# A change to a kernel

A Trainium2 kernel in Tile for eight cores. Each change is traced through the code before it is run; then its result is given, and at the end why.

## The inputs

From the reference program:

~~~python
D_MODEL = 1024
BATCH = 1
SEQ = 1024
DEPTH = 1
PLE_DIM = 256
D_MIX = D_MODEL
GDN_HEADS = 4
GDN_DK = 128
GDN_DV = 128
GDN_QK_W = GDN_HEADS * GDN_DK
GDN_V_W = GDN_HEADS * GDN_DV
GDN_CONV = 4
GDN_CHUNK = 64
CONF_CH = D_MIX - GDN_V_W
CONF_WIDTH = 31
N_GROUPS = 8
EXPERTS_PER_GROUP = 8
N_EXPERTS = N_GROUPS * EXPERTS_PER_GROUP
TOP_K = 2
D_EXPERT = 256
MOE_BLOCK = 128
EPS = 1e-6
IN_COLS = 2 * GDN_QK_W + 2 * GDN_V_W + 2 * GDN_HEADS + 2 * CONF_CH
kernel_name = 'hybrid_gdn_conformer_hmoe_block'
_drawn_inputs = setup_float32
def setup_float32(seed: int = 0) -> dict:
    key = jax.random.key(0)
    ks = jax.random.split(key, 24)
    f32 = jnp.float32
    def nrm(k, shape, scale):
        return jax.random.normal(k, shape, f32) * scale
    def gain(k, shape):
        return 1.0 + 0.05 * jax.random.normal(k, shape, f32)
    dt = jnp.exp(jax.random.uniform(ks[5], (DEPTH, GDN_HEADS), f32, np.log(1e-3), np.log(1e-1)))
    return {
        'x': nrm(ks[0], (BATCH, SEQ, D_MODEL), 1.0),
        'p': nrm(ks[1], (DEPTH, BATCH, SEQ, PLE_DIM), 1.0),
        'g_mix': gain(ks[2], (DEPTH, D_MODEL)),
        'w_in': nrm(ks[3], (DEPTH, D_MODEL, IN_COLS), D_MODEL ** -0.5),
        'w_conv_qkv': nrm(ks[4], (DEPTH, GDN_CONV, 2 * GDN_QK_W + GDN_V_W), GDN_CONV ** -0.5),
        'a_log': jnp.log(jax.random.uniform(ks[6], (DEPTH, GDN_HEADS), f32, 1.0, 16.0)),
        'dt_bias': dt + jnp.log(-jnp.expm1(-dt)),
        'g_gdn_out': gain(ks[7], (DEPTH, GDN_DV)),
        'b_glu': nrm(ks[8], (DEPTH, 2 * CONF_CH), 0.02),
        'w_conv_dw': nrm(ks[9], (DEPTH, CONF_WIDTH, CONF_CH), CONF_WIDTH ** -0.5),
        'b_conv_dw': nrm(ks[10], (DEPTH, CONF_CH), 0.02),
        'ln_conv_g': gain(ks[11], (DEPTH, CONF_CH)),
        'ln_conv_b': nrm(ks[12], (DEPTH, CONF_CH), 0.02),
        'w_out': nrm(ks[13], (DEPTH, D_MIX, D_MODEL), D_MIX ** -0.5),
        'g_moe': gain(ks[14], (DEPTH, D_MODEL)),
        'w_group_router': nrm(ks[15], (DEPTH, D_MODEL, N_GROUPS), D_MODEL ** -0.5),
        'w_expert_router': nrm(ks[16], (DEPTH, D_MODEL, N_EXPERTS), D_MODEL ** -0.5),
        'w_up': nrm(ks[17], (DEPTH, N_EXPERTS, D_MODEL, 2 * D_EXPERT), D_MODEL ** -0.5),
        'w_down': nrm(ks[18], (DEPTH, N_EXPERTS, D_EXPERT, D_MODEL), D_EXPERT ** -0.5),
        'g_ple': gain(ks[19], (DEPTH, D_MODEL)),
        'w_ple_gate': nrm(ks[20], (DEPTH, D_MODEL, D_MODEL), D_MODEL ** -0.5),
        'w_ple_proj': nrm(ks[21], (DEPTH, PLE_DIM, D_MODEL), PLE_DIM ** -0.5),
        'g_final': gain(ks[22], (D_MODEL,)),
    }
def setup_float32(seed=0):
    import zlib
    import numpy as np
    out = dict(_drawn_inputs(seed))
    spreads = {}
    factors = {'b_glu': 3.714, 'ln_conv_b': 4.496, 'g_ple': 6.908}
    for name, (base, spread) in spreads.items():
        noise = np.random.default_rng([zlib.crc32(name.encode()), seed]).standard_normal(out[name].shape)
        drawn = base * np.exp(spread * noise) if base else spread * noise
        out[name] = __import__('jax').numpy.asarray(drawn.astype(out[name].dtype))
    for name, factor in factors.items():
        out[name] = (out[name] * factor).astype(out[name].dtype)
    return out
def setup_inputs():
    return {k: jnp.asarray(v).astype(jnp.bfloat16) for k, v in setup_float32(0).items()}
~~~

## The kernel

This version passes the check below. Parts that the changes do not touch are left out, as marked.

~~~python
import math
import concourse.bass as bass
from concourse import mybir
from concourse.masks import make_identity
from concourse.libnrt import PhysicalAddress, get_dma_mask_from_physical, logical_to_physical_core_id
A = mybir.AluOpType
F = mybir.ActivationFunctionType
X = mybir.AxisListType
f32 = mybir.dt.float32
bf = mybir.dt.bfloat16
u32 = mybir.dt.uint32
ALL = [list(range(8))]
EPS = 1e-6
# ... lines 14 to 20 left out
def kernel(tc, ins, outs):
    nc = tc.nc
    out = outs[0]
    V, S, G, T = nc.vector, nc.scalar, nc.gpsimd, nc.tensor
# ... lines 25 to 30 left out
    vhd = V.snap(vpid // 2)
# ... lines 32 to 34 left out
    with P0c as P0, PSc as PS:
        def ps(tag="ps"):
            return PS.tile([128, 512], f32, name=tag, tag=tag, bufs=5 if tag == "ps" else 3)
        def psb(tag="ps"):
            return PS.tile([128, 1024], bf, name=tag + "b", tag=tag, bufs=5 if tag == "ps" else 3)
        def a2a(o, i, pat="R P S F -> S P R F", rep=False):
            with tc.collective(replica_groups=ALL, shared_outs=[o], sems=1) as cc:
                (recv,) = cc.sems
                if rep:
                    inc = cc.remote_dma_broadcast_einops(o, i, remote_sem=recv, repeat=pat)
                else:
                    inc = cc.remote_dma_broadcast_einops(o, i, remote_sem=recv, rearrange=pat)
                cc.wait_inc(recv, inc, acquire=[o])
# ... lines 48 to 51 left out
        gmr = t("gmr", [128, 1024])
        xo = t("xo", [128, 1024])
        po = t("po", [128, 256])
        mixc = t("mixc", [128, 8, 64])
        mixg = t("mixg", [128, 8, 64])
        ident = t("ident", [128, 128])
        vT = t("vT", [128, 24], f32)
# ... lines 59 to 66 left out
        phalf = t("phalf", [128, 8], f32)
        ones = t("ones", [128, 128])
# ... lines 69 to 71 left out
        P1 = P1c.__enter__()
        q1 = lambda n, s, d=bf: P1.tile(s, d, name=n)
        f2 = lambda n: P1.tile([128, 512], f32, name=n, tag="f2", bufs=4)
        PEc = tc.sbuf_pool(name="pe", bufs=1, side="right")
        PE_ = PEc.__enter__()
        qe = lambda n, s, d=bf: PE_.tile(s, d, name=n)
# ... lines 78 to 80 left out
        wi = qe("wi", [128, 6, 8, 128])
        wba = qe("wba", [128, 8, 8])
        vA = qe("vA", [20, 128])
        vB = qe("vB", [32, 128])
        vC = qe("vC", [32, 128])
        G.memset(vC[:], 0.0)
        al4 = q1("al4", [128, 4])
        dt4 = q1("dt4", [128, 4])
# ... lines 89 to 95 left out
        S.dma_start(out=vA[0:8, :], in_=ins["g_mix"][0].rearrange("(k p) -> k p", p=128))
        for i in range(4):
            nc.sync.dma_start(out=xm[:, i, :], in_=x[bass.ds(j * 512 + 128 * i, 128), :])
        S.dma_start(out=wba[:], in_=wik[:, :, 2048:2056])
        S.dma_start(out=al4[:], in_=ins["a_log"][:, :].broadcast_to([128, 4]))
        S.dma_start(out=dt4[:], in_=ins["dt_bias"][:, :].broadcast_to([128, 4]))
# ... lines 102 to 128 left out
        def ldu(e):
            nc.sync.dma_start(out=wu[:, e], in_=wup[bass.ds(pid * 64 + 8 * e, 8)].rearrange("k p c -> p k c"))
# ... lines 131 to 135 left out
        sel4 = q1("sel4", [128, 64])
# ... lines 137 to 148 left out
        jcol = q1("jcol", [128, 1], f32)
# ... lines 150 to 152 left out
        gA = qe("gA", [128, 20], f32)
        pv = psb("pf")
        T.transpose(pv[:, 0:8], vA[0:8, :], ident[0:8, 0:8])
        V.tensor_copy(gA[:, 0:8], pv[:, 0:8])
        n1 = qe("n1", [128, 8, 544])
# ... lines 158 to 173 left out
        pba = ps("pf")
# ... lines 175 to 177 left out
        rs = q1("rs", [128, 8], f32)
# ... lines 179 to 187 left out
        R = qe("R", [128, 544], f32)
        pR = ps("pf")
        for i in range(4):
            T.matmul(pR[:, 128 * i : 128 * i + 128], lhsT=onef[:], rhs=dR[:, i, :], start=True, stop=True)
        pRh = ps("pf")
        T.matmul(pRh[:, 0:32], lhsT=onef[0:32, :], rhs=dRh[:], start=True, stop=True)
        S.activation(R[:, 32:544], pR[:], F.Copy)
        S.activation(R[:, 0:32], pRh[:, 0:32], F.Copy)
        tri = q1("tri", [128, 128], f32)
        G.memset(tri[:], 1.0)
        t3 = tri[:].rearrange("p (b c) -> p b c", b=2)
        sel(t3, [[64, 2], [1, 64]], A.is_ge, 0, -1)
        sel(t3, [[-64, 2], [0, 64]], A.is_ge, 0, 1)
        kst = q1("kst", [128, 128], f32)
        G.memset(kst[:], 1.0)
        sel(kst[:], [[-1, 128]], A.is_gt, 0, 1)
        neg = q1("neg", [128, 128])
        G.memset(neg[:], 0.0)
        n3 = neg[:].rearrange("p (b c) -> p b c", b=2)
        sel(n3, [[64, 2], [1, 64]], A.is_ge, 0, -1, fill=-30000.0)
        sel(n3, [[-64, 2], [0, 64]], A.is_ge, 0, 1, fill=-30000.0)
        sbd = q1("sbd", [128, 128], f32)
        G.memset(sbd[:], 1.0)
        s3 = sbd[:].rearrange("p (b c) -> p b c", b=2)
        sel(s3, [[-64, 2], [-1, 64]], A.is_gt, 0, 1)
        sel(s3, [[64, 2], [0, 64]], A.is_ge, 63, -1)
        hsel = q1("hsel", [128, 2, 128], f32)
# ... lines 215 to 231 stand in the diff
            b = 1 << li
            nb = 128 // (2 * b)
            v = lm[:, li, :].rearrange("p (n h b) -> p n h b", h=2, b=b)[:, :, 1, :]
            G.memset(v, 1.0)
            sel(v, [[-2 * b, nb], [0, b]], A.is_ge, 0, 1)
            sel(v, [[2 * b, nb], [0, b]], A.is_ge, b - 1, -1)
        oc = q1("oc", [128, 128])
        G.memset(oc[:], 1.0 / 512.0)
        o128 = q1("o128", [128, 128])
        G.memset(o128[:], 4.0 / 128.0)
        G.memset(ut[:], 1.0)
        sel(ut[:], [[1, 128]], A.is_gt, 0, -1)
        G.iota(iot[:], pattern=[[1, 64]], base=0, channel_multiplier=0, allow_small_or_imprecise_dtypes=True)
# ... lines 245 to 422 stand in the diff
            nc.sync.dma_start(out=wu[:, e], in_=wup[bass.ds(pid * 64 + 8 * e, 8)].rearrange("k p c -> p k c"))
        def ldd(e):
            nc.sync.dma_start(out=wd[0][:, e], in_=wdn[bass.ds(pid * 16 + 2 * e, 2)].rearrange("k p c -> p k c"))
        def ldue(es, src):
            for e in es:
# ... lines 428 to 440 stand in the diff
        Xf = q1("Xf", [128, 8, 128])
        Xp = q1("Xp", [128, 9, 128])
        Sall = q1("Sall", [128, 8, 128])
        Qd = q1("Qd", [128, 512])
        Qe = q1("Qe", [128, 512])
        Yt = q1("Yt", [128, 512])
        zs = q1("zs", [128, 512])
        Sin = q1("Sin", [128, 128])
        o2 = q1("o2", [128, 512])
        oz = q1("oz", [128, 512])
# ... lines 451 to 463 stand in the diff
                    T.matmul(pU[:, 0:256], lhsT=Um[:, i, :], rhs=vk[:, i, :], start=True, stop=True)
                    if i % 2:
                        S.activation(uw[:, i, :], pU[:, 0:256], F.Copy, scale=br2[:, i : i + 1])
                    else:
                        V.tensor_scalar(uw[:, i, :], pU[:, 0:256], br2[:, i : i + 1], None, A.mult)
            def mk_AT(gp):
                for h in range(2):
                    pA = ps()
                    T.matmul(pA[:, 0:256], lhsT=ident[:], rhs=dg[:, 4 * h + 2 * gp : 4 * h + 2 * gp + 2, :], start=True, stop=False, skip_group_check=True)
                    for m in range(2):
                        i = 2 * gp + m
                        T.matmul(pA[:, 128 * m : 128 * m + 128], lhsT=uw[:, i, 128:256], rhs=kd[:, h, i, :], start=False, stop=(m == 1), skip_group_check=True)
                    dst = AT[:, h, 2 * gp : 2 * gp + 2, :].rearrange("p i c -> p (i c)")
                    if h:
                        V.tensor_copy(dst, pA[:, 0:256])
                    else:
                        S.activation(dst, pA[:, 0:256], F.Copy)
            pcv = ps("pf")
            def taps(lo, hi):
# ... lines 483 to 489 stand in the diff
                pks[n] = ps()
                T.matmul(pks[n][:, 0:128], lhsT=kd[:, h, i, :], rhs=uw[:, i, 0:128], start=True, stop=(n == 0))
            def xfm(n):
# ... lines 493 to 512 stand in the diff
                S.activation(Xp[:, n + 1, :], pks[n][:, 0:128], F.Copy)
# ... lines 514 to 543 stand in the diff
            for i in range(4):
                T.matmul(po_[:, 128 * i : 128 * i + 128], lhsT=uw[:, i, 0:128], rhs=qkT[:, i, :], start=(i == 0), stop=False, skip_group_check=True)
            for n in range(8):
                T.matmul(po_[:, 64 * n : 64 * n + 64], lhsT=Xp[:, n, :], rhs=Qe[:, 64 * n : 64 * n + 64], start=False, stop=False, skip_group_check=True)
# ... lines 548 to 566 stand in the diff
            pS = ps("pf")
            for h in range(4):
                T.matmul(pS[:, 0:128], lhsT=oc[:], rhs=mc[:, 128 * h : 128 * h + 128], start=(h == 0), stop=(h == 3))
            for a, src in ((0, mc), (1, c2[:])):
                for h in range(4):
                    T.matmul(pS[:, 128 + a : 129 + a], lhsT=src[:, 128 * h : 128 * h + 128], rhs=oc[:, 0:1], start=(h == 0), stop=(h == 3))
            lt_ = P1.tile([128, 512], f32, name="lt", tag="fz", bufs=3)
# ... lines 574 to 577 left out
            V.tensor_tensor(v1, lt_[:, 129:130], v1, A.subtract)
            V.tensor_scalar(v1, v1, 0.0, EPS, A.max, A.add)
            G.tensor_tensor(v1, v1, mhalf[:, 0:1], A.pow)
            dl = lt_[:, 256:384]
            V.tensor_scalar(dl, ident[:], v1, None, A.mult)
            cnb_ = P1.tile([128, 512], f32, name="cnb", tag="fz", bufs=3)
            cnb = cnb_[:].rearrange("p (i c) -> p i c", i=4)
            pS2 = ps("pf")
            T.matmul(pS2[:, 0:128], lhsT=onef[:], rhs=dl, start=True, stop=True)
            cn_ = P1.tile([128, 512], f32, name="cn", tag="fz", bufs=3)
            cn = cn_[:].rearrange("p (i c) -> p i c", i=4)
            V.tensor_tensor(cn, mc.rearrange("p (h c) -> p h c", h=4), mu.unsqueeze(1).broadcast_to([128, 4, 128]), A.subtract)
            for h in range(4):
                V.tensor_scalar(cn[:, h, :], cn[:, h, :], vT[:, 16 + h : 17 + h], None, A.mult)
            V.tensor_tensor(cn, cn, pS2[:, 0:128].unsqueeze(1).broadcast_to([128, 4, 128]), A.mult)
            tl_ = P1.tile([128, 512], f32, name="tl", tag="f2", bufs=4)
            tl = tl_[:].rearrange("p (i c) -> p i c", i=4)
            yc = q1("yc", [128, 4, 128])
            for h in range(4):
                S.activation(tl[:, h, :], cn[:, h, :], F.Tanh, bias=vT[:, 20 + h : 21 + h])
                V.tensor_scalar(cnb[:, h, :], cn[:, h, :], vT[:, 20 + h : 21 + h], None, A.add)
            for h in range(4):
                V.scalar_tensor_tensor(yc[:, h, :], tl[:, h, :], 1.0, cnb[:, h, :], A.add, A.mult)
        exc.__exit__(None, None, None)
        PEc.__exit__(None, None, None)
        PWc = tc.sbuf_pool(name="pw", bufs=1, side="right", reuse_waits="tile")
# ... lines 604 to 611 stand in the diff
        for k in range(2):
            T.transpose(ptp[:, 128 * k : 128 * k + 128], po[:, 128 * k : 128 * k + 128], ident[:])
        if True:
            V.tensor_copy(pT[:].rearrange("p a b -> p (a b)"), ptp[:, 0:256])
        for n in range(2):
# ... lines 617 to 619 left out
            if True:
                S.activation(pph[:, 512 * n : 512 * n + 512], pz2[:], F.Copy, scale=0.5)
        phs = [ps("pf"), ps("pf")]
        for n in range(2):
            T.matmul(phs[n][:], lhsT=ident[:], rhs=xo[:, 512 * n : 512 * n + 512], start=True, stop=False)
        for n in range(2):
            for h in range(4):
                T.matmul(phs[n][:], lhsT=mixg[:, 2 * h : 2 * h + 2, :], rhs=wo[:, h, 512 * n : 512 * n + 512], start=False, stop=False)
# ... lines 628 to 631 left out
        with tc.sbuf_pool(name="p2", bufs=1, reuse_waits="tile") as P2:
            q2_ = lambda n, s, d=bf: P2.tile(s, d, name=n)
            st = q2_("st", [128, 24], f32)
            jk = q2_("jk", [128, 512])
            hb = P2.tile([128, 1024], bf, name="hb", tag="hb")
# ... lines 637 to 706 left out
            with tc.collective(replica_groups=ALL, shared_outs=[r[:] for r in Xr], sems=4) as cc:
                incs = []
                for q in range(4):
# ... lines 710 to 723 left out
                    incs.append(cc.remote_dma_broadcast_einops(Xr[q][:].rearrange("p r k f -> p r (k f)"), Xs[:].rearrange("p r k f -> p r (k f)"), remote_sem=cc.sems[q], rearrange="R P S F -> S P R F"))
                for q in range(4):
                    cc.wait_inc(cc.sems[q], incs[q], acquire=[Xr[q][:]])
# ... lines 727 to 733 left out
            pc2 = [ps("pf"), ps("pf")]
            Yps, Yrs, acts = {}, {}, {}
            def up(e):
                xq, io = Xr[e // 2], (e % 2) * 16
                pu = ps()
# ... lines 739 to 747 left out
            def down(e):
                pc, ee = divmod(e, 2)
                if ee == 0:
                    Yps[pc] = P2.tile([128, 2, 1024], bf, name="Yp", tag="xs", bufs=4)
                    Yrs[pc] = P2.tile([128, 2, 1024], bf, name="Yr", tag="yr", bufs=3)
# ... lines 753 to 777 left out
            def overflow():
                nmax = nc.values_load(cmi[0:1, 0:1], min_val=0, max_val=256)
                with tc.If(nmax > CAP):
# ... lines 781 to 789 left out
                    li = q2_("li", [128, 17], mybir.dt.int32)
# ... lines 791 to 831 left out
                pct = ps("pf")
# ... lines 833 to 862 left out
            pwm2 = ps("pf")
# ... lines 864 to 892 left out
            pwm3 = ps("pf")
# ... lines 894 to 915 left out
            with tc.collective(replica_groups=ALL, shared_outs=[o[:] for o in oa], sems=4) as cc:
# ... lines 917 to 919 left out
                for arm in tc.SwitchCoreId([mybir.EngineType.Pool]):
# ... lines 921 to 924 left out
                    for n in range(4):
                        cc.remote_dma(
                            oa[n][:, rank, :], of[:, 256 * n : 256 * n + 256],
                            remote_sem=cc.sems[n], pid=d0.pnc, routing_id=d0.rid, dma_engine_mask=masks[rank],
                        )
                    if rank == 0:
                        for n in range(4):
                            cc.wait_inc(cc.sems[n], sum(m.bit_count() for m in masks), acquire=[oa[n][:]])
# ... lines 933 to 939 left out
~~~

## The check

Each version is built for the chip and then run in the instruction-level simulator with its race detector on. The run must end, and the outputs must be finite and agree with the reference within bounds. A version can fail by a data race, a semaphore race, a deadlock, NaN or inf, wrong values, a read of memory that it has not written, or a refusal by the build. The simulator fills memory that was never written with NaN and refuses most reads of bytes that still belong to an earlier tile. Tile gives a tile its slot at its first write; tiles of one tag take their slots in the order in which the code first writes them, while other ready work may be reordered; a deadlock over slots is found when the kernel is built. The race detector takes semaphore waits and drains, with what follows from them, as order. Queue order serves between TensorE's matmuls and transposes, except in the row-tile case below; on another engine it does not order a compute instruction's write after an earlier compute instruction's read, whatever the distance. It also counts as data races, when nothing orders them, two engines on one PSUM bank and 32-partition quadrant, reads included; two matmuls from different row tiles of one tiling mode into one bank and quadrant; and two Pool instructions in which different Q7 cores both read or both write the same 16 partitions, the cores being counted from each operand's start partition. A wait on an engine's compute instruction covers its earlier compute instructions. Most reads of SBUF or PSUM bytes last written under another tensor's name are refused, padding included.

## Change 1, to the kernel above

~~~diff
--- before.py
+++ after.py
@@ -215,17 +215,6 @@
         G.memset(hsel[:], 0.0)
         G.memset(hsel[0:64, 0, :], 1.0)
         G.memset(hsel[64:128, 1, :], 1.0)
-        pvq = psb("pf")
-        T.transpose(pvq[:, 0:20], vA[0:20, :], ident[0:20, 0:20])
-        V.tensor_copy(gA[:, 8:20], pvq[:, 8:20])
-        dq = qe("dq", [128, 12, 128])
-        for db in (1, 0, 2):
-            G.tensor_tensor(
-                dq[:].rearrange("p (i b) c -> p b i c", b=3)[:, db],
-                ident[:].unsqueeze(1).broadcast_to([128, 4, 128]),
-                gA[:, 8:20].rearrange("p (i b) -> p b i", b=3)[:, db].unsqueeze(2).broadcast_to([128, 4, 128]),
-                A.mult,
-            )
         lm = q1("lm", [128, 6, 128])
         G.memset(lm[:], 0.0)
         for li in range(6):
@@ -245,178 +234,34 @@
         G.iota(iob[:], pattern=[[1, 16]], base=-128, channel_multiplier=0, allow_small_or_imprecise_dtypes=True)
         raw = qe("raw", [128, 3, 544])
         kq = q1("kq", [128, 2, 512])
+        kT, qT = kq[:, 0, :], kq[:, 1, :]
         vt = q1("vt", [128, 512])
-        def proj(b):
-            for hf in (1, 0):
-                c = slice(272 * hf, 272 * hf + 272)
-                pp_ = ps("pf" if b else "ps")
-                for k in range(8):
-                    T.matmul(pp_[:, 0:272], lhsT=wi[:, b, k, :], rhs=n1[:, k, c], start=(k == 0), stop=(k == 7))
-                V.tensor_tensor(raw[:, b, c], pp_[:, 0:272], R[:, c], A.mult)
-        def conv4(b):
-            pc = ps("pf" if b else "ps")
-            db = [1, 0, 2][b]
-            for i in range(4):
-                T.matmul(pc[:], lhsT=dq[:, 3 * i + db, :], rhs=raw[:, b, 29 + i : 29 + i + 512], start=(i == 0), stop=(i == 3))
-            th = f2("th")
-            S.activation(th[:], pc[:], F.Tanh, scale=0.5)
-            dst = vt[:] if b == 2 else kq[:, b, :]
-            V.scalar_tensor_tensor(dst, th[:], 1.0, pc[:], A.add, A.mult)
+        dq = qe("dq", [128, 12, 128])
         ba = q1("ba", [128, 4, 8], f32)
-        ba_i = V.tensor_tensor(ba[:], pba[:, 0:32].rearrange("p (i c) -> p i c", c=8), rs[:, 0:4].unsqueeze(2).broadcast_to([128, 4, 8]), A.mult)
         sc = q1("sc", [128, 64], f32)
         bet, y, ay, g = sc[:, 0:4], sc[:, 4:8], sc[:, 8:12], sc[:, 12:16]
-        S.activation(al4[:], al4[:], F.Exp)
-        V.tensor_copy(bet.unsqueeze(2), ba[:, :, bass.ds(vhd, 1)])
-        with tc.issue_after(ba_i.ins):
-            V.tensor_copy(sc[:, 20:21], dt4[:, bass.ds(vhd, 1)])
-            V.tensor_copy(sc[:, 21:22], al4[:, bass.ds(vhd, 1)])
-        V.tensor_scalar(y.unsqueeze(2), ba[:, :, bass.ds(vhd + 4, 1)], sc[:, 20:21], None, A.add)
-        V.scalar_tensor_tensor(ay, y, -1.0, y, A.mult, A.max)
-        S.activation(ay, ay, F.Exp, scale=-1.0)
-        ln_i = S.activation(ay, ay, F.Ln, bias=1.0)
-        V.scalar_tensor_tensor(g, y, 0.0, ay, A.max, A.add)
-        V.tensor_scalar(g, g, sc[:, 21:22], -1.0, A.mult, A.mult)
+        eg = sc[:, 24:40]
+        sk, br2, sq, ngc = sc[:, 40:44], sc[:, 44:48], sc[:, 48:52], sc[:, 52:56]
         gt_ = f2("gt")
         gt = gt_[:].rearrange("p (i c) -> p i c", i=4)
-        for i in range(4):
-            V.tensor_scalar(gt[:, i, :], tri[:], g[:, i : i + 1], None, A.mult)
-        pg = ps("pf")
-        T.matmul(pg[:, 0:4], lhsT=tri[:], rhs=g, start=True, stop=True)
-        T.matmul(pg[:, 4:8], lhsT=sbd[:], rhs=g, start=True, stop=True)
-        T.matmul(pg[:, 8:12], lhsT=hsel[:, 0, :], rhs=g, start=True, stop=True)
-        T.matmul(pg[:, 12:16], lhsT=hsel[:, 1, :], rhs=g, start=True, stop=True)
-        eg = sc[:, 24:40]
-        S.activation(eg, pg[:, 0:16], F.Exp)
-        proj(0)
-        pD = ps()
-        for i in range(4):
-            T.matmul(pD[:, 128 * i : 128 * i + 128], lhsT=kst[:], rhs=gt[:, i, :], start=True, stop=False)
-            T.matmul(pD[:, 128 * i : 128 * i + 128], lhsT=ident[:], rhs=neg[:], start=False, stop=True)
         Dm = q1("Dm", [128, 512], f32)
-        S.activation(Dm[:], pD[:], F.Exp)
-        with tc.issue_after(ln_i.ins):
-            S.activation(bet, bet, F.Tanh, scale=0.5)
-        V.tensor_scalar(bet, bet, 0.5, 0.5, A.mult, A.add)
-        conv4(0)
-        kT, qT = kq[:, 0, :], kq[:, 1, :]
-        k2 = P1.tile([128, 512], bf, name="k2", tag="kq2")
-        V.tensor_tensor(k2[:], kT, kT, A.mult)
-        pk = ps()
-        for i in range(4):
-            T.matmul(pk[:, i : i + 1], lhsT=k2[:, 128 * i : 128 * i + 128], rhs=ones[:, 0:1], start=True, stop=True)
-        sk, br2, sq, ngc = sc[:, 40:44], sc[:, 44:48], sc[:, 48:52], sc[:, 52:56]
-        V.tensor_scalar(sk, pk[:, 0:4], 4 * EPS, None, A.add)
-        V.reciprocal(br2, sk)
-        V.tensor_tensor(br2, br2, bet, A.mult)
-        G.tensor_tensor(sq, sk, phalf[:, 0:4], A.pow)
-        V.tensor_scalar(ngc, eg[:, 0:4], -1.0, None, A.mult)
+        Dm3 = Dm[:].rearrange("p (i c) -> p i c", i=4)
         LT = q1("LT", [128, 4, 128])
         qkT = q1("qkT", [128, 4, 128])
-        Dm3 = Dm[:].rearrange("p (i c) -> p i c", i=4)
         Tm = q1("Tm", [128, 4, 128])
         Um = q1("Um", [128, 4, 128])
         Mb = q1("Mb", [128, 6, 4, 128])
-        pG = ps()
-        for i in range(4):
-            T.matmul(pG[:, 128 * i : 128 * i + 128], lhsT=kT[:, 128 * i : 128 * i + 128], rhs=kT[:, 128 * i : 128 * i + 128], start=True, stop=True)
-        for i in range(4):
-            V.scalar_tensor_tensor(LT[:, i, :], pG[:, 128 * i : 128 * i + 128], br2[:, i : i + 1], Dm3[:, i, :], A.mult, A.mult)
-        for li in range(6):
-            eng = V if li < 2 else G
-            eng.tensor_tensor(Mb[:, li], LT[:], lm[:, li, :].unsqueeze(1).broadcast_to([128, 4, 128]), A.mult)
-        V.tensor_tensor(Um[:], ident[:].unsqueeze(1).broadcast_to([128, 4, 128]), Mb[:, 0], A.subtract)
-        pt0 = psb()
-        for i in range(4):
-            T.transpose(pt0[:, 128 * i : 128 * i + 128], Um[:, i, :], ident[:])
-        S.activation(Tm[:].rearrange("p i c -> p (i c)"), pt0[:, 0:512], F.Copy)
         nP = q1("nP", [128, 4, 128])
-        for li in range(1, 6):
-            for gp in range(2):
-                r = slice(2 * gp, 2 * gp + 2)
-                pP = ps()
-                for ii in range(2):
-                    i = 2 * gp + ii
-                    T.matmul(pP[:, 128 * ii : 128 * ii + 128], lhsT=Mb[:, li, i, :], rhs=Tm[:, i, :], start=True, stop=True)
-                S.activation(nP[:, r, :].rearrange("p i c -> p (i c)"), pP[:, 0:256], F.Copy, scale=-1.0)
-                if li < 5:
-                    pT_ = ps()
-                    for ii in range(2):
-                        i = 2 * gp + ii
-                        o_ = pT_[:, 128 * ii : 128 * ii + 128]
-                        T.matmul(o_, lhsT=ident[:], rhs=Tm[:, i, :], start=True, stop=False)
-                        T.matmul(o_, lhsT=Um[:, i, :], rhs=nP[:, i, :], start=False, stop=True)
-                pX = ps()
-                for ii in range(2):
-                    i = 2 * gp + ii
-                    T.matmul(pX[:, 128 * ii : 128 * ii + 128], lhsT=nP[:, i, :], rhs=Um[:, i, :], start=True, stop=True)
-                if li < 5:
-                    S.activation(Tm[:, r, :].rearrange("p i c -> p (i c)"), pT_[:, 0:256], F.Copy)
-                V.tensor_tensor(Um[:, r, :], pX[:, 0:256].rearrange("p (i c) -> p i c", i=2), Um[:, r, :], A.add)
         vk = q1("vk", [128, 4, 256])
         kd = q1("kd", [128, 2, 4, 128])
+        dg = q1("dg", [128, 8, 128])
+        vB2 = qe("vB2", [128, 4], f32)
+        vCT = qe("vCT", [128, 32], f32)
+        bcv, ggo, bu, bgh = vB2[:, 0:1], vB2[:, 1:2], vB2[:, 2:3], vB2[:, 3:4]
+        u = qe("u", [128, 544])
         G.memset(kd[64:128, 0], 0.0)
         G.memset(kd[0:64, 1], 0.0)
-        ptk = psb("pf")
-        for i in range(4):
-            T.transpose(ptk[:, 128 * i : 128 * i + 128], kT[:, 128 * i : 128 * i + 128], ident[:])
-        k4 = ptk[:, 0:512].rearrange("p (i c) -> p i c", i=4)
-        for h in range(2):
-            rr = slice(64 * h, 64 * h + 64)
-            V.tensor_tensor(kd[rr, h], k4[rr], eg[rr, 4:8].unsqueeze(2).broadcast_to([64, 4, 128]), A.mult)
-        V.tensor_tensor(vk[:, :, 128:256], k4, ngc.unsqueeze(2).broadcast_to([128, 4, 128]), A.mult)
-        proj(2)
-        conv4(2)
-        ptv = psb("pf")
-        for i in range(4):
-            T.transpose(ptv[:, 128 * i : 128 * i + 128], vt[:, 128 * i : 128 * i + 128], ident[:])
-        for i in range(4):
-            S.activation(vk[:, i, 0:128], ptv[:, 128 * i : 128 * i + 128], F.Copy, scale=sq[:, i : i + 1])
-        dg = q1("dg", [128, 8, 128])
-        G.tensor_tensor(dg[:], ident[:].unsqueeze(1).broadcast_to([128, 8, 128]), eg[:, 8:16].unsqueeze(2).broadcast_to([128, 8, 128]), A.mult)
-        pvb = psb("pf")
-        vB2 = qe("vB2", [128, 4], f32)
-        T.transpose(pvb[:, 0:28], vB[0:28, :], ident[0:28, 0:28])
-        T.transpose(pvb[:, 64:96], vC[:], ident[0:32, 0:32])
-        V.tensor_copy(vT[:], pvb[:, 0:24])
-        V.tensor_copy(vB2[:], pvb[:, 24:28])
-        vCT = qe("vCT", [128, 32], f32)
-        V.tensor_copy(vCT[:], pvb[:, 64:96])
-        V.tensor_scalar(vT[:, 16:24], vT[:, 16:24], 0.5, None, A.mult)
-        V.tensor_scalar(vB2[:, 3:4], vB2[:, 3:4], 0.5, None, A.mult)
-        bcv, ggo, bu, bgh = vB2[:, 0:1], vB2[:, 1:2], vB2[:, 2:3], vB2[:, 3:4]
-        dwu = PE_.tile([128, 4096], bf, name="dwu", tag="xmdw")
-        dw2 = dwu[:, 0:2048].rearrange("p (b g c) -> p b g c", b=2, g=16)
-        u2 = dwu[:, 2048:3136].rearrange("p (b t) -> p b t", b=2)
-        for hf in range(2):
-            G.tensor_tensor(
-                dwu[:, 1024 * hf : 1024 * hf + 1024].rearrange("p (a c) -> p a c", a=16),
-                sel4[:].unsqueeze(1).broadcast_to([128, 16, 64]),
-                vCT[:, 16 * hf : 16 * hf + 16].unsqueeze(2).broadcast_to([128, 16, 64]),
-                A.mult,
-            )
-        G.memset(u2[64:128, :, 543:544], 0.0)
         fz = lambda n: P1.tile([128, 512], f32, name=n, tag="fz", bufs=3)
-        u = qe("u", [128, 544])
-        for hf in range(2):
-            c = slice(272 * hf, 272 * hf + 272)
-            pgt = ps("pf")
-            for k in range(8):
-                T.matmul(pgt[:, 0:272], lhsT=wi[:, 4, k, :], rhs=n1[:, k, c], start=(k == 0), stop=(k == 7))
-            tg = fz("tg")
-            V.tensor_tensor(tg[:, 0:272], pgt[:, 0:272], R[:, c], A.mult)
-            S.activation(tg[:, 0:272], tg[:, 0:272], F.Tanh, scale=0.5, bias=bgh)
-            pu = ps("pf")
-            for k in range(8):
-                T.matmul(pu[:, 0:272], lhsT=wi[:, 3, k, :], rhs=n1[:, k, c], start=(k == 0), stop=(k == 7))
-            tu = fz("tu")
-            V.tensor_tensor(tu[:, 0:272], pu[:, 0:272], R[:, c], A.mult)
-            V.tensor_scalar(tu[:, 0:272], tu[:, 0:272], bu, None, A.add)
-            V.scalar_tensor_tensor(u[:, c], tg[:, 0:272], 1.0, tu[:, 0:272], A.add, A.mult)
-        V.tensor_scalar(u[:, 0:32], u[:, 0:32], jcol[:], None, A.mult)
-        for b in range(2):
-            V.tensor_copy(u2[0:64, b, 2:544], u[64 * b : 64 * b + 64, 2:544])
-            V.tensor_copy(u2[64:128, b, 2:543], u[64 * b : 64 * b + 64, 3:544])
         wu = t("wu", [128, 8, 8, 512])
         wd = [None]
         def ldu(e):
@@ -428,13 +273,9 @@
                 G.tensor_copy(wu[0:1, e, 0, 0:1], src)
             for e in es:
                 ldu(e)
-        V.tensor_copy(gmr[0:1, 0:1], u[0:1, 543:544])
+        ldu(0)
         nc.sync.dma_start(out=gmr[:], in_=ins["g_moe"][:, :].broadcast_to([128, 1024]))
-        ldue([0, 1], u[0:1, 543:544])
-        dE = P1.tile([128, 4, 128], bf, name="dE", tag="kq2")
-        G.tensor_tensor(dE[:], ident[:].unsqueeze(1).broadcast_to([128, 4, 128]), eg[:, 0:4].unsqueeze(2).broadcast_to([128, 4, 128]), A.mult)
-        proj(1)
-        conv4(1)
+        ldu(1)
         cT = q1("cT", [128, 8, 64])
         uw = q1("uw", [128, 4, 256])
         AT = q1("AT", [128, 2, 4, 128])
@@ -451,13 +292,240 @@
         frb = q1("frb", [128, 512])
         V.tensor_copy(Xf[:, 0, :], ident[:])
         V.memset(Xp[:, 0, :], 0.0)
-        q2 = P1.tile([128, 512], bf, name="q2", tag="kq2")
-        G.tensor_tensor(q2[:], qT, qT, A.mult)
         e128 = q1("e128", [128, 128])
         V.memset(e128[:], 16.0 * 128.0 * EPS)
         exc = tc.collective(replica_groups=ALL, shared_outs=[Sall[:], mixc[:], mixg[:]], sems=3)
         cc = exc.__enter__()
         with tc.manual_schedule(engines={mybir.EngineType.PE, mybir.EngineType.DVE, mybir.EngineType.Activation}):
+            class Fill:
+                def __init__(self, items):
+                    self.items, self.pos = items, 0
+                def take(self, n):
+                    while self.pos < len(self.items):
+                        kind, fn = self.items[self.pos]
+                        if kind and n <= 0:
+                            return
+                        n -= kind
+                        fn()
+                        self.pos += 1
+            def mm8(b, hf, tile):
+                c = slice(272 * hf, 272 * hf + 272)
+                def one(k):
+                    if k == 0:
+                        tile[0] = ps("pf" if b else "ps")
+                    T.matmul(tile[0][:, 0:272], lhsT=wi[:, b, k, :], rhs=n1[:, k, c], start=(k == 0), stop=(k == 7))
+                return [(1, lambda k=k: one(k)) for k in range(8)]
+            def rawev(b, hf, tile):
+                c = slice(272 * hf, 272 * hf + 272)
+                return lambda: V.tensor_tensor(raw[:, b, c], tile[0][:, 0:272], R[:, c], A.mult)
+            pcs = {}
+            def conv4m(b, i):
+                if i == 0:
+                    pcs[b] = ps("pf" if b else "ps")
+                db = [1, 0, 2][b]
+                T.matmul(pcs[b][:], lhsT=dq[:, 3 * i + db, :], rhs=raw[:, b, 29 + i : 29 + i + 512], start=(i == 0), stop=(i == 3))
+            ths = {}
+            def conv4t(b):
+                ths[b] = f2("th")
+                S.activation(ths[b][:], pcs[b][:], F.Tanh, scale=0.5)
+            def conv4v(b):
+                dst = vt[:] if b == 2 else kq[:, b, :]
+                V.scalar_tensor_tensor(dst, ths[b][:], 1.0, pcs[b][:], A.add, A.mult)
+            pvq = psb("pf")
+            T.transpose(pvq[:, 0:20], vA[0:20, :], ident[0:20, 0:20])
+            V.tensor_tensor(ba[:], pba[:, 0:32].rearrange("p (i c) -> p i c", c=8), rs[:, 0:4].unsqueeze(2).broadcast_to([128, 4, 8]), A.mult)
+            V.tensor_copy(gA[:, 8:20], pvq[:, 8:20])
+            for db in (1, 0, 2):
+                G.tensor_tensor(
+                    dq[:].rearrange("p (i b) c -> p b i c", b=3)[:, db],
+                    ident[:].unsqueeze(1).broadcast_to([128, 4, 128]),
+                    gA[:, 8:20].rearrange("p (i b) -> p b i", b=3)[:, db].unsqueeze(2).broadcast_to([128, 4, 128]),
+                    A.mult,
+                )
+            S.activation(al4[:], al4[:], F.Exp)
+            V.tensor_copy(sc[:, 20:21], dt4[:, bass.ds(vhd, 1)])
+            V.tensor_scalar(y.unsqueeze(2), ba[:, :, bass.ds(vhd + 4, 1)], sc[:, 20:21], None, A.add)
+            V.scalar_tensor_tensor(ay, y, -1.0, y, A.mult, A.max)
+            S.activation(ay, ay, F.Exp, scale=-1.0)
+            S.activation(ay, ay, F.Ln, bias=1.0)
+            V.tensor_copy(bet.unsqueeze(2), ba[:, :, bass.ds(vhd, 1)])
+            V.tensor_copy(sc[:, 21:22], al4[:, bass.ds(vhd, 1)])
+            tk = [[None], [None]]
+            for kind, fn in mm8(0, 1, tk[1]):
+                fn()
+            V.scalar_tensor_tensor(g, y, 0.0, ay, A.max, A.add)
+            V.tensor_scalar(g, g, sc[:, 21:22], -1.0, A.mult, A.mult)
+            rawev(0, 1, tk[1])()
+            for kind, fn in mm8(0, 0, tk[0]):
+                fn()
+            S.activation(bet, bet, F.Tanh, scale=0.5)
+            for i in range(4):
+                V.tensor_scalar(gt[:, i, :], tri[:], g[:, i : i + 1], None, A.mult)
+            rawev(0, 0, tk[0])()
+            tv = [[None], [None]]
+            FL1 = Fill(mm8(2, 1, tv[1]) + mm8(2, 0, tv[0]))
+            FL1.take(3)
+            for i in range(4):
+                conv4m(0, i)
+            conv4t(0)
+            V.tensor_scalar(bet, bet, 0.5, 0.5, A.mult, A.add)
+            pD = ps()
+            for i in range(4):
+                T.matmul(pD[:, 128 * i : 128 * i + 128], lhsT=kst[:], rhs=gt[:, i, :], start=True, stop=False)
+                T.matmul(pD[:, 128 * i : 128 * i + 128], lhsT=ident[:], rhs=neg[:], start=False, stop=True)
+            conv4v(0)
+            S.activation(Dm[:], pD[:], F.Exp)
+            k2 = P1.tile([128, 512], bf, name="k2", tag="kq2")
+            V.tensor_tensor(k2[:], kT, kT, A.mult)
+            pG = ps()
+            for i in range(4):
+                T.matmul(pG[:, 128 * i : 128 * i + 128], lhsT=kT[:, 128 * i : 128 * i + 128], rhs=kT[:, 128 * i : 128 * i + 128], start=True, stop=True)
+            ptk = psb("pf")
+            for i in range(4):
+                T.transpose(ptk[:, 128 * i : 128 * i + 128], kT[:, 128 * i : 128 * i + 128], ident[:])
+            k4 = ptk[:, 0:512].rearrange("p (i c) -> p i c", i=4)
+            pk = ps()
+            for i in range(4):
+                T.matmul(pk[:, i : i + 1], lhsT=k2[:, 128 * i : 128 * i + 128], rhs=ones[:, 0:1], start=True, stop=True)
+            pg = ps()
+            T.matmul(pg[:, 0:4], lhsT=tri[:], rhs=g, start=True, stop=True)
+            T.matmul(pg[:, 4:8], lhsT=sbd[:], rhs=g, start=True, stop=True)
+            T.matmul(pg[:, 8:12], lhsT=hsel[:, 0, :], rhs=g, start=True, stop=True)
+            T.matmul(pg[:, 12:16], lhsT=hsel[:, 1, :], rhs=g, start=True, stop=True)
+            S.activation(eg, pg[:, 0:16], F.Exp)
+            V.tensor_scalar(sk, pk[:, 0:4], 4 * EPS, None, A.add)
+            V.reciprocal(br2, sk)
+            V.tensor_tensor(br2, br2, bet, A.mult)
+            G.tensor_tensor(sq, sk, phalf[:, 0:4], A.pow)
+            pt0 = [None, None]
+            for gp in range(2):
+                r = slice(2 * gp, 2 * gp + 2)
+                for i in (2 * gp, 2 * gp + 1):
+                    V.scalar_tensor_tensor(LT[:, i, :], pG[:, 128 * i : 128 * i + 128], br2[:, i : i + 1], Dm3[:, i, :], A.mult, A.mult)
+                lmb = lambda li: lm[:, li, :].unsqueeze(1).broadcast_to([128, 2, 128])
+                V.tensor_tensor(Mb[:, 0, r], LT[:, r], lmb(0), A.mult)
+                V.tensor_tensor(Um[:, r], ident[:].unsqueeze(1).broadcast_to([128, 2, 128]), Mb[:, 0, r], A.subtract)
+                V.tensor_tensor(Mb[:, 1, r], LT[:, r], lmb(1), A.mult)
+                FL1.take(5 if gp else 4)
+                pt0[gp] = psb()
+                for i in (2 * gp, 2 * gp + 1):
+                    T.transpose(pt0[gp][:, 128 * (i % 2) : 128 * (i % 2) + 128], Um[:, i, :], ident[:])
+                S.activation(Tm[:, r].rearrange("p i c -> p (i c)"), pt0[gp][:, 0:256], F.Copy)
+            for li in range(2, 6):
+                G.tensor_tensor(Mb[:, li], LT[:], lm[:, li, :].unsqueeze(1).broadcast_to([128, 4, 128]), A.mult)
+            G.tensor_tensor(dg[:], ident[:].unsqueeze(1).broadcast_to([128, 8, 128]), eg[:, 8:16].unsqueeze(2).broadcast_to([128, 8, 128]), A.mult)
+            dE = P1.tile([128, 4, 128], bf, name="dE", tag="kq2")
+            G.tensor_tensor(dE[:], ident[:].unsqueeze(1).broadcast_to([128, 4, 128]), eg[:, 0:4].unsqueeze(2).broadcast_to([128, 4, 128]), A.mult)
+            V.tensor_scalar(ngc, eg[:, 0:4], -1.0, None, A.mult)
+            FL1.take(99)
+            rawev(2, 1, tv[1])()
+            rawev(2, 0, tv[0])()
+            tq_ = [[None], [None]]
+            FL2 = Fill(mm8(1, 1, tq_[1]) + mm8(1, 0, tq_[0]))
+            def vkk(i):
+                S.activation(vk[:, i, 128:256], k4[:, i, :], F.Copy, scale=ngc[:, i : i + 1])
+            def vkv(i):
+                S.activation(vk[:, i, 0:128], ptv[:, 128 * i : 128 * i + 128], F.Copy, scale=sq[:, i : i + 1])
+            def kd1(i):
+                S.activation(kd[64:128, 1, i, :], k4[64:128, i, :], F.Copy, scale=eg[64:128, 4 + i : 5 + i])
+            for li in range(1, 6):
+                pPs, pTs, pXs = {}, {}, {}
+                for gp in range(2):
+                    r = slice(2 * gp, 2 * gp + 2)
+                    pPs[gp] = ps()
+                    for ii in range(2):
+                        i = 2 * gp + ii
+                        T.matmul(pPs[gp][:, 128 * ii : 128 * ii + 128], lhsT=Mb[:, li, i, :], rhs=Tm[:, i, :], start=True, stop=True)
+                    S.activation(nP[:, r, :].rearrange("p i c -> p (i c)"), pPs[gp][:, 0:256], F.Copy, scale=-1.0)
+                if li in (3, 4, 5):
+                    FL2.take(1 if li < 5 else 2)
+                if li < 5:
+                    for gp in range(2):
+                        pTs[gp] = ps()
+                        for ii in range(2):
+                            T.matmul(pTs[gp][:, 128 * ii : 128 * ii + 128], lhsT=ident[:], rhs=Tm[:, 2 * gp + ii, :], start=(ii == 0), stop=False, skip_group_check=True)
+                for gp in range(2):
+                    r = slice(2 * gp, 2 * gp + 2)
+                    if li < 5:
+                        for ii in range(2):
+                            i = 2 * gp + ii
+                            T.matmul(pTs[gp][:, 128 * ii : 128 * ii + 128], lhsT=Um[:, i, :], rhs=nP[:, i, :], start=False, stop=(ii == 1), skip_group_check=True)
+                    pXs[gp] = ps()
+                    for ii in range(2):
+                        i = 2 * gp + ii
+                        T.matmul(pXs[gp][:, 128 * ii : 128 * ii + 128], lhsT=nP[:, i, :], rhs=Um[:, i, :], start=True, stop=True)
+                    if li < 5:
+                        S.activation(Tm[:, r, :].rearrange("p i c -> p (i c)"), pTs[gp][:, 0:256], F.Copy)
+                    V.tensor_tensor(Um[:, r, :], pXs[gp][:, 0:256].rearrange("p (i c) -> p i c", i=2), Um[:, r, :], A.add)
+                if li == 1:
+                    conv4m(2, 0)
+                    conv4m(2, 1)
+                    vkk(0)
+                    vkk(1)
+                    V.tensor_tensor(kd[0:64, 0], k4[0:64], eg[0:64, 4:8].unsqueeze(2).broadcast_to([64, 4, 128]), A.mult)
+                if li == 2:
+                    conv4m(2, 2)
+                    conv4m(2, 3)
+                    vkk(2)
+                    conv4t(2)
+                    vkk(3)
+                    conv4v(2)
+                if li == 3:
+                    FL2.take(3)
+                    kd1(0)
+                    kd1(1)
+                    pvb = psb("pf")
+                    T.transpose(pvb[:, 0:28], vB[0:28, :], ident[0:28, 0:28])
+                    T.transpose(pvb[:, 64:96], vC[:], ident[0:32, 0:32])
+                    V.tensor_copy(vT[:], pvb[:, 0:24])
+                    V.tensor_copy(vB2[:], pvb[:, 24:28])
+                    V.tensor_copy(vCT[:], pvb[:, 64:96])
+                    V.tensor_scalar(vT[:, 16:24], vT[:, 16:24], 0.5, None, A.mult)
+                    V.tensor_scalar(vB2[:, 3:4], vB2[:, 3:4], 0.5, None, A.mult)
+                if li == 4:
+                    ptv = psb("pf")
+                    for i in range(4):
+                        T.transpose(ptv[:, 128 * i : 128 * i + 128], vt[:, 128 * i : 128 * i + 128], ident[:])
+                    FL2.take(2)
+                    kd1(2)
+                    kd1(3)
+                    vkv(0)
+                    rawev(1, 1, tq_[1])() if FL2.pos >= 8 else None
+                if li == 5:
+                    vkv(1)
+                    vkv(2)
+                    vkv(3)
+            FL2.take(8 - FL2.pos)
+            rawev(1, 1, tq_[1])() if FL2.pos == 8 else None
+            dwu = PE_.tile([128, 4096], bf, name="dwu", tag="xmdw")
+            dw2 = dwu[:, 0:2048].rearrange("p (b g c) -> p b g c", b=2, g=16)
+            u2 = dwu[:, 2048:3136].rearrange("p (b t) -> p b t", b=2)
+            for hf in range(2):
+                G.tensor_tensor(
+                    dwu[:, 1024 * hf : 1024 * hf + 1024].rearrange("p (a c) -> p a c", a=16),
+                    sel4[:].unsqueeze(1).broadcast_to([128, 16, 64]),
+                    vCT[:, 16 * hf : 16 * hf + 16].unsqueeze(2).broadcast_to([128, 16, 64]),
+                    A.mult,
+                )
+            G.memset(u2[64:128, :, 543:544], 0.0)
+            tg = {}
+            def gev(hf):
+                c = slice(272 * hf, 272 * hf + 272)
+                tg[hf] = fz("tg")
+                V.tensor_tensor(tg[hf][:, 0:272], tgt[hf][0][:, 0:272], R[:, c], A.mult)
+                S.activation(tg[hf][:, 0:272], tg[hf][:, 0:272], F.Tanh, scale=0.5, bias=bgh)
+            def uev(hf):
+                c = slice(272 * hf, 272 * hf + 272)
+                tu = fz("tu")
+                V.tensor_tensor(tu[:, 0:272], tut[hf][0][:, 0:272], R[:, c], A.mult)
+                S.activation(tu[:, 0:272], tu[:, 0:272], F.Identity, bias=bu)
+                V.scalar_tensor_tensor(u[:, c], tg[hf][:, 0:272], 1.0, tu[:, 0:272], A.add, A.mult)
+            tgt, tut = [[None], [None]], [[None], [None]]
+            g1, u1, g0, u0 = mm8(4, 1, tgt[1]), mm8(3, 1, tut[1]), mm8(4, 0, tgt[0]), mm8(3, 0, tut[0])
+            FL3 = Fill(
+                g1 + u1[:3] + [(0, lambda: gev(1))] + u1[3:] + g0[:3] + [(0, lambda: uev(1))] + g0[3:]
+                + u0[:3] + [(0, lambda: gev(0))] + u0[3:]
+            )
             def mk_uw(gp):
                 for i in (2 * gp, 2 * gp + 1):
                     pU = ps()
@@ -483,7 +551,6 @@
                 for g_ in range(lo, hi):
                     for b in range(2):
                         T.matmul(pcv[64 * b : 64 * b + 64, :], lhsT=dw2[:, b, g_, :], rhs=u2[:, b, 2 + 2 * g_ : 514 + 2 * g_], start=(g_ == 0), stop=(g_ == 15), tile_position=(0, 64 * b))
-            TAP = [5, 5, 5, 10, 10, 16, 16, 16]
             pks = {}
             def kdm(n):
                 i, h = n // 2, n % 2
@@ -493,20 +560,23 @@
                 i, h = n // 2, n % 2
                 pX1 = ps()
                 T.matmul(pX1[:, 0:128], lhsT=AT[:, h, i, :], rhs=Xf[:, n, :], start=True, stop=True)
-                V.tensor_copy(Xf[:, n + 1, :], pX1[:, 0:128])
+                S.activation(Xf[:, n + 1, :], pX1[:, 0:128], F.Copy)
             mk_uw(0)
+            FL2.take(3)
             mk_uw(1)
-            pGq = ps("pf")
-            for i in range(4):
-                T.matmul(pGq[:, 128 * i : 128 * i + 128], lhsT=kT[:, 128 * i : 128 * i + 128], rhs=qT[:, 128 * i : 128 * i + 128], start=True, stop=True)
-            pE = ps("pf")
-            T.matmul(pE[:], lhsT=ones[:], rhs=dE[:].rearrange("p i c -> p (i c)"), start=True, stop=True)
+            FL2.take(99)
+            rawev(1, 0, tq_[0])()
             kdm(0)
             S.activation(Xp[:, 1, :], pks[0][:, 0:128], F.Copy)
             mk_AT(0)
+            FL3.take(2)
             mk_AT(1)
             kdm(1)
-            taps(0, 5)
+            for i in range(4):
+                conv4m(1, i)
+            conv4t(1)
+            conv4v(1)
+            q2 = P1.tile([128, 512], bf, name="q2", tag="kq2")
             for n in range(1, 8):
                 i, h = n // 2, n % 2
                 T.matmul(pks[n][:, 0:128], lhsT=AT[:, h, i, :], rhs=Xp[:, n, :], start=False, stop=True)
@@ -514,30 +584,38 @@
                 if n < 7:
                     kdm(n + 1)
                 xfm(n - 1)
-                if n == 1:
+                if n == 3:
+                    pE = ps("pf")
+                    T.matmul(pE[:], lhsT=ones[:], rhs=dE[:].rearrange("p i c -> p (i c)"), start=True, stop=True)
+                    G.tensor_tensor(q2[:], qT, qT, A.mult)
+                    pGq = ps("pf")
+                    for i in range(4):
+                        T.matmul(pGq[:, 128 * i : 128 * i + 128], lhsT=kT[:, 128 * i : 128 * i + 128], rhs=qT[:, 128 * i : 128 * i + 128], start=True, stop=True)
                     V.tensor_tensor(qkT[:].rearrange("p i c -> p (i c)"), pGq[:], Dm[:], A.mult)
-                if n == 2:
                     V.tensor_tensor(Qd[:], qT, pE[:], A.mult)
-                if n == 3:
+                elif n == 6:
                     pQ = ps("pf")
                     for i in range(4):
                         T.matmul(pQ[:, 128 * i : 128 * i + 128], lhsT=uw[:, i, 128:256], rhs=qkT[:, i, :], start=True, stop=True)
                     V.tensor_tensor(Qe[:], Qd[:], pQ[:], A.add)
-                taps(TAP[n - 1], TAP[n])
+                else:
+                    FL3.take(3)
             inc0 = cc.remote_dma_broadcast_einops(Sall[:], Xp[:, 8, :], remote_sem=cc.sems[0], repeat="R P F -> S P R F")
-            S.activation(cT[:].rearrange("p a b -> p (a b)"), pcv[:], F.Identity, bias=bcv, scale=0.5)
-            inc2 = cc.remote_dma_broadcast_einops(mixc[:], cT[:], remote_sem=cc.sems[1], rearrange="R P S F -> S P R F")
             cc.wait_inc(cc.sems[0], inc0, acquire=[Sall[:]])
+            ldue([2], Sall[0:1, 0, 0:1])
             pY = ps()
             for n in range(8):
                 T.matmul(pY[:, 64 * n : 64 * n + 64], lhsT=Xf[:, n, :], rhs=Qe[:, 64 * n : 64 * n + 64], start=True, stop=True)
             S.activation(Yt[:], pY[:], F.Copy)
+            FL3.take(99)
             pz = ps("pf")
             for k in range(8):
                 T.matmul(pz[:], lhsT=wi[:, 5, k, :], rhs=n1[:, k, 32:544], start=(k == 0), stop=(k == 7))
             zr = fz("zr")
             V.tensor_tensor(zr[:], pz[:], R[:, 32:544], A.mult)
             tz = fz("tz")
+            uev(0)
+            V.tensor_scalar(u[:, 0:32], u[:, 0:32], jcol[:], None, A.mult)
             S.activation(tz[:], zr[:], F.Tanh, scale=0.5)
             pl_ = S.preload_act_table_set("natural_log_exp_and_others")
             po_ = ps()
@@ -548,19 +626,26 @@
             pM = ps()
             T.matmul(pM[:], lhsT=e128[:], rhs=q2[:], start=True, stop=False)
             V.tensor_scalar(Sin[:], Sall[:, bass.ds(vsl, 1), :].rearrange("p a b -> p (a b)"), jcol[:], None, A.mult)
+            for b in range(2):
+                V.tensor_copy(u2[0:64, b, 2:544], u[64 * b : 64 * b + 64, 2:544])
+                V.tensor_copy(u2[64:128, b, 2:543], u[64 * b : 64 * b + 64, 3:544])
             V.scalar_tensor_tensor(zs[:], tz[:], 1.0, zr[:], A.add, A.mult)
             T.matmul(po_[:], lhsT=Sin[:], rhs=Yt[:], start=False, stop=True, skip_group_check=True)
             S.activation(o2[:], po_[:], F.Square)
             V.scalar_tensor_tensor(oz[:], po_[:], ggo, zs[:], A.mult, A.mult)
+            taps(0, 4)
             T.matmul(pM[:], lhsT=o128[:], rhs=o2[:], start=False, stop=True)
+            taps(4, 16)
             fr = f2("fr")
             S.activation(fr[:], pM[:], F.Ln, bias=eps2c[:])
             S.activation(frb[:], fr[:], F.Exp, scale=-0.5)
             yg = q1("yg", [128, 8, 64])
             V.tensor_tensor(yg[:].rearrange("p a b -> p (a b)"), oz[:], frb[:], A.mult)
             inc1 = cc.remote_dma_broadcast_einops(mixg[:], yg[:], remote_sem=cc.sems[2], rearrange="R P S F -> S P R F")
+            S.activation(cT[:].rearrange("p a b -> p (a b)"), pcv[:], F.Identity, bias=bcv, scale=0.5)
+            inc2 = cc.remote_dma_broadcast_einops(mixc[:], cT[:], remote_sem=cc.sems[1], rearrange="R P S F -> S P R F")
+            cc.wait_inc(cc.sems[2], inc1, acquire=[mixg[:]])
             cc.wait_inc(cc.sems[1], inc2, acquire=[mixc[:]])
-            cc.wait_inc(cc.sems[2], inc1, acquire=[mixg[:]])
             c2 = q1("c2", [128, 512])
             mc = mixc[:].rearrange("p a b -> p (a b)")
             V.tensor_tensor(c2[:], mc, mc, A.mult)
@@ -604,8 +689,8 @@
         PW = PWc.__enter__()
         wd[0] = PW.tile([128, 8, 2, 1024], bf, name="wd")
         G.tensor_copy(wd[0][0:1, 0:4, 0, 0:1], mixg[0:1, 0:4, 0:1])
-        G.tensor_copy(wu[0:1, 2:5, 0, 0:1], mixg[0:1, 0:3, 0:1])
-        for l, e in ((ldd, 0), (ldd, 1), (ldu, 2), (ldd, 2), (ldu, 3), (ldd, 3), (ldu, 4)):
+        G.tensor_copy(wu[0:1, 3:5, 0, 0:1], mixg[0:1, 0:2, 0:1])
+        for l, e in ((ldd, 0), (ldd, 1), (ldd, 2), (ldu, 3), (ldd, 3), (ldu, 4)):
             l(e)
         pT = q1("pT", [128, 2, 128])
         ptp = psb()
~~~

### Trace

1. Hunks, in order.
 - Removes the early `pvq`/`gA`/`dq` block; it returns inside the manual schedule.
 - Replaces `proj`, `conv4` and the whole solve by declarations. `raw`, `kq`, `vt`, `dq`, `Um`, `Mb`, `vk`, `kd`, `dg`, `u` are allocated without writes, and two memsets of `kd` are kept.
 - `ldu(0)`, the `gmr` load and `ldu(1)` lose the gate copies that read `u`.
 - The manual schedule gains `Fill`, `mm8`, `rawev`, `conv4m/t/v`, the solve, and the fill lists `FL1`, `FL2`, `FL3`. Tags: ps (5), pf (3), f2 (4), fz (3), kq2 (1), xmdw.
 - `TAP` is dropped and `taps` moves to after the `Sall` exchange; `xfm` evacuates on ScalarE; `conv4m(1, i)` and `q2` come after `mk_AT`.
 - `ldue([2], ...)` follows the `Sall` wait; the `mixc` send follows the `mixg` send; the later load list drops `(ldu, 2)`.

2. Does `pvq`, a fourth pf tile behind `pba`, `pR`, `pRh`, stall PE for ever? `pR` and `pRh` are read by the two `S.activation(R...)` lines. `pba` is read by the `ba` multiply, which precedes the `gA` copy on VectorE and does not need `pvq`. Every wait points at work that can proceed. The lines between `pba` and `pR` are left out, but no printed line makes a cycle.

3. `Fill.take(n)` by hand. A kind-1 item runs while n > 0 and reduces n by one; a kind-0 item runs regardless of n. `FL1` holds 16 kind-1 items: `take(3)` gives pos 3, `take(4)` gives 7, `take(5)` gives 12, `take(99)` gives 16. So `tv[1]` and `tv[0]` are both complete before `rawev(2, 1)` and `rawev(2, 0)`, which are called unconditionally. Together they write `raw[:, 2, 0:544]`. `conv4m(2, ...)` reads columns 29 to 543 of it afterwards, all written.

4. pf slots in that stretch: `tv[1]`, `ptk` and `tv[0]` are live together, which is three, with `pvq` already freed by the `gA` copy. Next comes `pcs[2]` at li = 1, after `rawev` has freed two. `ptk` stays until `kd1(3)` at li = 4. This fits.

5. Block 0: all of `mm8(0, 1)` runs, then `rawev(0, 1)`, then `mm8(0, 0)`, then `rawev(0, 0)`. Both halves of `raw[:, 0]` are in place before `conv4m(0, i)`. The K block is sound.

6. Block 1, the query projection, goes through `FL2`, also 16 kind-1 items: 0 to 7 fill `tq_[1]` (columns 272 to 543), 8 to 15 fill `tq_[0]`. Counting through the loop:
 - li = 1 and li = 2: no take, pos 0.
 - li = 3: `FL2.take(1 if li < 5 else 2)` gives 1; its tail block has `FL2.take(3)`, giving 4.
 - li = 4: take(1) gives 5; its tail block has `FL2.take(2)`, giving 7. Then `rawev(1, 1, tq_[1])() if FL2.pos >= 8 else None` sees 7 and does nothing.
 - li = 5: take(2) runs items 7 and 8, giving 9. Item 8 is k = 0 of `tq_[0]`.

7. After the loop comes `FL2.take(8 - FL2.pos)`, that is take(-1). The next item has kind 1 and n <= 0, so it returns at once with pos still 9. Then `rawev(1, 1, tq_[1])() if FL2.pos == 8 else None` compares 9 with 8 and does nothing. Is there a third call? The later lines are `FL2.take(3)` (12), `FL2.take(99)` (16) and `rawev(1, 0, tq_[0])()`, which only handles half 0. No other printed line calls `rawev(1, 1, ...)`, and `raw` is declared in this same region, so its only writers are the `rawev` calls.

8. Consequence: `raw[:, 1, 272:544]` is never written. `rawev(1, 0)` writes `raw[:, 1, 0:272]`. `conv4m(1, 0)` then reads `raw[:, 1, 29:541]`, of which columns 272 to 540 have no writer; `conv4m(1, 3)` reads 32 to 543, where 272 to 543 have none. The path from there goes `pcs[1]`, `conv4t(1)`, `conv4v(1)`, `qT`, then `pGq`, `Qd` and `q2`. In the removed code `proj(1)` wrote both halves with `for hf in (1, 0)`, so the reader was covered. A full-tile write or memset of `raw` that could cover the gap? None is printed.

9. Does something stop the build earlier? pf from li = 5: `tq_[0]` takes the slot that `ptk` left, beside `tq_[1]` and `ptv`. `tq_[1]` has no reader, so it is released after its eighth matmul. Then `tgt[1]`, `pcs[1]`; at n = 3, `pE` and `pGq` beside `tgt[1]`, three in all, with `pcs[1]` freed by `conv4v(1)` earlier on VectorE. `FL3` has consumed 2 + 3 + 3 = 8 items by n = 2; at n = 4 it runs `u1[:3]` and then `gev(1)`, freeing `tgt[1]`. `pQ` at n = 6 and `tgt[0]` at n = 7 fit beside `tut[1]`. `take(99)` runs `uev(1)` before `tut[0]` is first written. No pf cycle.

10. ps tag: in one li trip, `pPs[0]`, `pPs[1]`, `pTs[0]`, `pTs[1]`, `pXs[0]` make five, and `pXs[1]` can take the slot of `pPs[0]`, which the `nP` activation frees before anything depends on `pXs[1]`. The chain holds at most two `pks` tiles and one `pX1`. No stall.

11. fz order of first writes: `tg`(1), `tu`(1), `tg`(0), `zr`, `tu`(0), `tz`. At `tu`(0) the live tiles are `tg`(0), `zr` and itself. `tz` waits for the `u` multiply on VectorE, which needs the ScalarE Identity issued before `tz`. This drains. Tag kq2: `k2` is read by `pk`, then `dE` by `pE` at n = 3, then `q2` is written after it; the order is satisfiable.

12. The `pT` group: the first identity matmul has `start=(ii == 0)`, the second column range does not. The Trainium skill's PSUM page says the starting matmul clears the bits of its whole bank over the quadrants written, so the second range overwrites first and then accumulates. The values are sound. `pvb`, `dwu`, `u2` and `u[:, 0:32]` are written before `taps(0, 4)`; the `u2` copies follow the `jcol` multiply.

13. Weighing. The skipped `rawev(1, 1)` follows from fixed Python counts, so it occurs on every schedule and every core. It is met when `conv4m(1, 0)` reads the query block, before any output exists. If the memory was never touched, NaN fills those columns; if it belonged to an earlier tile, the read is refused. In either case the root is a read of bytes without a writer under that name. No slot cycle or illegal operand turned up ahead of it. The forecast is failure by an unwritten read, with NaN as its possible visible form.

Verdict before the run: it reads memory that it has not written, or goes out of bounds (chance of passing: 3 in 100).

### Result

The version read memory that it had not written, or went out of bounds.

~~~text
concourse.bass_interp.WorkerFailure: Worker process crashed during simulation: 1 (exit code 1), 2 (exit code 1), 3 (exit code 1), 4 (exit code 1), 5 (exit code 1), 6 (exit code 1), 7 (exit code 1), 8 (exit code 1)
Worker 1 raised RuntimeError: Attempt to read data for sbuf tensor raw_370 (id: 61) accessed memory that's partially uninitialized
(The other workers' errors are in this exception's `raised`, and on stderr.)
~~~

## Trying a fix

Steps 6 to 8 found this fault. `raw_370`, partially uninitialized on workers 1 to 8, is `raw`, whose `raw[:, 1, 272:544]` has no writer. The repair must run `rawev(1, 1, tq_[1])` exactly once, after `FL2` item 7 and before `conv4m(1, 0)`; the call after the loop is already there.

~~~diff
--- before.py
+++ after.py
@@ -497,5 +497,5 @@
                     vkv(3)
             FL2.take(8 - FL2.pos)
-            rawev(1, 1, tq_[1])() if FL2.pos == 8 else None
+            rawev(1, 1, tq_[1])()
             dwu = PE_.tile([128, 4096], bf, name="dwu", tag="xmdw")
             dw2 = dwu[:, 0:2048].rearrange("p (b g c) -> p b g c", b=2, g=16)
~~~

After the loop `FL2.pos` is 9, so all eight matmuls of `tq_[1]` are issued; the call at li = 4 stays idle at 7, so the evacuation runs once. Both halves of the query block then have writers. `tq_[1]` keeps its pf slot slightly longer, but `ptv` is freed by `vkv(3)` and leaves room for `tgt[1]`, so no cycle appears. The remaining risk is a later fault that the early stop hid, in the taps, exchanges or left-out lines. Chance of passing: 85 in 100.

The patched version passed the check.

The patched version passed and was not run on a chip. The patch cures the fault and gives up no part of the change; the idle guard at li = 4 stays. Taking 1 item instead of 2 at li = 5 would reach position 8 and also mend it. One claim in the cause is too wide: "on workers 1 to 8" fits the crashes, but the error naming `raw_370` is printed for "Worker 1" alone.

## Why change 1 failed

The rule that decides the case is the check's own: a plain matmul's read of SBUF bytes that were never written is refused, and the message reports that refusal. Before the change, `for hf in (1, 0)` in `proj` evicted each half right after its eight matmuls, so no counter could skip one. A chip would be harmed (not run): the queries in columns 240 to 511 would be computed partly or wholly from leftover SBUF bytes.

The trace in hindsight. The forecast was right, and by the real cause. Steps 6 and 7 decided it, and step 8's column ranges also hold.

Step 2 rested partly on left-out lines, as it said. The result settles step 13's open choice between NaN and a refused read: the read was refused. Since the simulation started, the build had accepted the slot orders of steps 9 to 11. The patched version keeps the order of first writes in every tag, and its pass showed no second fault.

To carry over. When a change doles out work from a list by counts and hangs an eviction on the list position, run the counter through every trip and check that one of the tests holds at the place where it stands, since a position can be passed inside one `take`, and that each tile half read later has an emitted writer.
